# A change to a kernel

A Trainium2 kernel in Tile for eight cores. Each change is traced through the code before it is run; then its result is given, and at the end why.

## The inputs

From the reference program:

~~~python
D_MODEL = 1024
BATCH = 1
SEQ = 512
DEPTH = 2
N_MIXERS = 2
N_RET = (DEPTH + 1) // 2
N_FOX = DEPTH // 2
D_PLE = 256
D_FF = 2816
EPS = 1e-6
RET_DK = 256
RET_HEADS = D_MODEL // RET_DK
RET_DV = 2 * RET_DK
RET_CHUNK = 128
ROPE_BASE = 10000.0
RET_IN = RET_HEADS * (2 * RET_DK + 2 * RET_DV)
FOX_DH = 64
FOX_HEADS = D_MODEL // FOX_DH
FOX_BLOCK = 128
FOX_IN = 3 * FOX_HEADS * FOX_DH + FOX_HEADS
kernel_name = "hybrid_retention_forgetting_attention_macaron"
_drawn_inputs = setup_float32
def setup_float32(seed: int = 0) -> dict:
    key = jax.random.key(0)
    ks = jax.random.split(key, 14)
    f32 = jnp.float32
    nrm = lambda k, shape, fan: jax.random.normal(k, shape, f32) * (fan ** -0.5)
    return {
        "x": jax.random.normal(ks[0], (BATCH, SEQ, D_MODEL), f32),
        "p": jax.random.normal(ks[1], (DEPTH, BATCH, SEQ, D_PLE), f32),
        "norm_w": 1.0 + 0.02 * jax.random.normal(ks[2], (DEPTH, 4, D_MODEL), f32),
        "ffn_w_in": nrm(ks[3], (DEPTH, 2, D_MODEL, 2 * D_FF), D_MODEL),
        "ffn_w_out": nrm(ks[4], (DEPTH, 2, D_FF, D_MODEL), D_FF),
        "ret_w_in": nrm(ks[5], (N_RET, D_MODEL, RET_IN), D_MODEL),
        "ret_gn_w": 1.0 + 0.02 * jax.random.normal(ks[6], (N_RET, RET_HEADS, RET_DV), f32),
        "ret_w_out": nrm(ks[7], (N_RET, RET_HEADS * RET_DV, D_MODEL), RET_HEADS * RET_DV),
        "fox_w_in": nrm(ks[8], (N_FOX, D_MODEL, FOX_IN), D_MODEL),
        "fox_b_f": jax.random.uniform(ks[9], (N_FOX, FOX_HEADS), f32, 1.0, 4.0),
        "fox_w_out": nrm(ks[10], (N_FOX, D_MODEL, D_MODEL), D_MODEL),
        "ple_w_proj": nrm(ks[11], (DEPTH, D_PLE, D_MODEL), D_PLE),
        "ple_w_gate": nrm(ks[12], (DEPTH, D_MODEL, D_MODEL), D_MODEL),
        "final_norm_w": 1.0 + 0.02 * jax.random.normal(ks[13], (D_MODEL,), f32),
    }
def setup_float32(seed=0):
    import zlib
    import numpy as np
    out = dict(_drawn_inputs(seed))
    spreads = {}
    factors = {}
    for name, (base, spread) in spreads.items():
        noise = np.random.default_rng([zlib.crc32(name.encode()), seed]).standard_normal(out[name].shape)
        drawn = base * np.exp(spread * noise) if base else spread * noise
        out[name] = __import__('jax').numpy.asarray(drawn.astype(out[name].dtype))
    for name, factor in factors.items():
        out[name] = (out[name] * factor).astype(out[name].dtype)
    return out
def setup_inputs():
    return {k: jnp.asarray(v).astype(jnp.bfloat16) for k, v in setup_float32(0).items()}
~~~

## The kernel

This version passes the check below.

~~~python
import numpy as np
import ml_dtypes
import concourse.bass as bass
from concourse import mybir
F32 = mybir.dt.float32
BF = mybir.dt.bfloat16
I32 = mybir.dt.int32
AF = mybir.ActivationFunctionType
OP = mybir.AluOpType
AX = mybir.AxisListType
G = [list(range(8))]
NS = 4
T = 512 // NS
TL = T // 8
EPS = 1e-6
MAGIC = 0x5F3759DF
ALL = ("core_a", "core_b", "hbm")
def input_shard_spec():
    return {
        "ffn_w_out": (None, None, ALL, None),
        "ret_gn_w": (None, ("core_a", "core_b"), "hbm"),
        "ret_w_out": (None, ALL, None),
        "fox_b_f": (None, ALL),
        "fox_w_out": (None, ALL, None),
    }
def _tables():
    t = {}
    half = 128
    inv = (10000.0 ** (-np.arange(half, dtype=np.float32) / np.float32(half))).astype(np.float32)
    ang = (np.arange(512, dtype=np.float32)[None, :] * inv[:, None]).astype(np.float32)
    t["cos"] = np.cos(ang).astype(np.float32)
    t["sin"] = np.sin(ang).astype(np.float32)
    lg = np.log1p(-np.exp2(-5.0 - np.arange(4, dtype=np.float64)))
    x = np.arange(512)[None, :] - np.arange(128)[:, None]
    dec = np.where(x[None] >= 0, np.exp(lg[:, None, None] * np.maximum(x, 0)[None]), 0.0) / 16.0
    t["dec"] = np.repeat(dec, 2, axis=0).astype(np.float32)
    sel = np.zeros((8, 128, 8), np.float32)
    for c in range(8):
        sel[c, :, (c // 2) * 2:(c // 2) * 2 + 2] = 1.0
    t["sel"] = sel
    t["ident"] = np.eye(128, dtype=np.float32)
    t["tri"] = (np.arange(128)[:, None] <= np.arange(128)[None, :]).astype(np.float32)
    t["nmask"] = np.where(np.arange(128)[None, :] <= np.arange(128)[:, None], 0.0, -1e30).astype(np.float32)
    ep = np.zeros((128, 128), np.float32)
    rem = np.float32(EPS)
    for i in range(3):
        pc = rem.astype(ml_dtypes.bfloat16).astype(np.float32)
        ep[i] = pc
        rem = np.float32(rem - pc)
    t["eps"] = ep
    s6 = np.zeros((6, 2, 128), np.float32)
    s6[0:3, 0] = 1.0
    s6[3:6, 1] = 1.0
    t["sel6"] = s6
    return t
def kernel(tc, ins, outs):
    nc = tc.nc
    out = outs[0]
    tb = _tables()
    bf16 = ml_dtypes.bfloat16
    dr = {
        "cos": nc.inline_tensor(tb["cos"], name="t_cos"),
        "sin": nc.inline_tensor(tb["sin"], name="t_sin"),
        "dec": nc.inline_tensor(tb["dec"], name="t_dec"),
        "sel": nc.inline_tensor(tb["sel"], name="t_sel"),
        "identf": nc.inline_tensor(tb["ident"], name="t_identf"),
        "identb": nc.inline_tensor(tb["ident"].astype(bf16), name="t_identb"),
        "tri": nc.inline_tensor(tb["tri"], name="t_tri"),
        "nmask": nc.inline_tensor(tb["nmask"].astype(bf16), name="t_nmask"),
        "eps": nc.inline_tensor(tb["eps"].astype(bf16), name="t_eps"),
        "sel6": nc.inline_tensor(tb["sel6"].astype(bf16), name="t_sel6"),
    }
    import contextlib
    es = contextlib.ExitStack()
    with es:
        wp = es.enter_context(tc.sbuf_pool(name="wp", bufs=1))
        ap = es.enter_context(tc.sbuf_pool(name="ap", bufs=2))
        pp = es.enter_context(tc.psum_pool(name="pp", bufs=1))
        V, A, P, S = nc.vector, nc.scalar, nc.tensor, nc.sync
        ET = mybir.EngineType
        es.enter_context(tc.manual_schedule(engines={ET.PE, ET.Activation, ET.DVE, ET.Pool, ET.SP}))
        def wt(shape, dt, name, bufs=1):
            return wp.tile(shape, dt, name=name, bufs=bufs)
        xt = wt([128, 4, 1024], BF, "big", 3)
        xo = wt([NS * TL, 1024], BF, "xo")
        nw = wt([9, 1024], BF, "nw")
        identb = wt([128, 128], BF, "identb")
        for t in range(1):
            S.dma_start(out=xt[:, t, :], in_=ins["x"][0, 128 * t:128 * t + 128, :])
        pid = nc.sync.partition_id()
        warm = wt([128, 1], F32, "warm")
        V.memset(warm[:], 0.0)
        A.activation(warm[:], warm[:], AF.Tanh)
        A.dma_start(out=identb[:], in_=dr["identb"][:])
        A.dma_start(out=nw[0:8, :], in_=ins["norm_w"].rearrange("l n d -> (l n) d"))
        A.dma_start(out=nw[8:9, :], in_=ins["final_norm_w"].rearrange("(o d) -> o d", o=1))
        W = {}
        MB = 1 << 20
        queue = []
        key = [None]
        def ld(out, in_, nbytes):
            queue.append((out, in_, nbytes, key[0]))
        def need(k):
            last = max((i for i, q in enumerate(queue) if q[3] == k), default=-1)
            for _ in range(last + 1):
                o, i, n, _k = queue.pop(0)
                S.dma_start(out=o, in_=i)
        def pump(budget=None, after=None):
            while queue and (budget is None or budget > 0):
                o, i, n, _k = queue.pop(0)
                ins_ = S.dma_start(out=o, in_=i)
                if after is not None:
                    tc.add_manual_dep(ins_.ins, after.ins.name, mybir.DependencyInfo(
                        mybir.DependencyClass.Sync, mybir.DependencyReason.DATA), reason="load pacing")
                if budget is not None:
                    budget -= n
        def load_ffn(l, j, split=2):
            key[0] = ("ffn", l, j)
            wi = wt([128, 2, 8, 352], BF, "wi", 2)
            src = ins["ffn_w_in"][l, j].rearrange("(k p) f -> p k f", p=128)
            kk = 8 // split
            for i in range(split):
                for h in range(2):
                    ld(wi[:, h, kk * i:kk * i + kk, :],
                       src[:, kk * i:kk * i + kk, bass.ds(pid * 352 + 2816 * h, 352)], 0.69 * MB / split)
            wo = wt([128, 3, 1024], BF, "wo", 2)
            ld(wo[:, 0:2, :], ins["ffn_w_out"][l, j, 0:256, :].rearrange("(k p) d -> p k d", p=128), 0.5 * MB)
            ld(wo[0:96, 2, :], ins["ffn_w_out"][l, j, 256:352, :], 0.19 * MB)
            W["wi", l, j] = wi
            W["wo", l, j] = wo
        load_ffn(0, 0)
        for t in range(1, 4):
            queue.insert(3 + t, (xt[:, t, :], ins["x"][0, 128 * t:128 * t + 128, :], 0, None))
        def own(dst, src):
            S_ = src.rearrange("(s c i) d -> s c i d", s=NS, i=TL)
            for s in range(NS):
                ld(dst[s * TL:s * TL + TL, :], S_[s, bass.ds(pid, 1)].rearrange("o i d -> (o i) d"), 0)
        own(xo, ins["x"][0])
        pump()
        cos = wt([128, 512], F32, "cos")
        sin = wt([128, 512], F32, "sin")
        dec = wt([128, 512], F32, "dec")
        sel = wt([128, 8], F32, "sel")
        identf = wt([128, 128], F32, "identf")
        epsb = wt([128, 128], BF, "epsb")
        tri = wt([128, 128], F32, "tri")
        nmask = wt([128, 128], BF, "nmask")
        sel6 = wt([6, 2, 128], BF, "sel6")
        ld(epsb[:], dr["eps"][:], 0)
        key[0] = "ret"
        wr = wt([128, 8, 4, 256], BF, "big", 3)
        rs = ins["ret_w_in"][0].rearrange("(k p) f -> p k f", p=128)
        hd = pid // 2
        for k2 in range(2):
            ks = slice(4 * k2, 4 * k2 + 4)
            ld(wr[:, ks, 0, :], rs[:, ks, bass.ds(hd * 256, 256)], 0.25 * MB)
            ld(wr[:, ks, 1, :], rs[:, ks, bass.ds(hd * 256 + 1024, 256)], 0.25 * MB)
            ld(wr[:, ks, 2, :], rs[:, ks, bass.ds(pid * 256 + 2048, 256)], 0.25 * MB)
            ld(wr[:, ks, 3, :], rs[:, ks, bass.ds(pid * 256 + 4096, 256)], 0.25 * MB)
        ld(cos[:], dr["cos"][:], 0.25 * MB)
        ld(sin[:], dr["sin"][:], 0.25 * MB)
        ld(dec[:], dr["dec"][bass.ds(pid, 1)].rearrange("o p f -> (o p) f"), 0.25 * MB)
        ld(sel[:], dr["sel"][bass.ds(pid, 1)].rearrange("o p f -> (o p) f"), 0)
        ld(identf[:], dr["identf"][:], 0.06 * MB)
        gnw = wt([128, 2], BF, "gnw")
        for i in range(2):
            ld(gnw[:, i:i + 1], ins["ret_gn_w"][0, 0, 128 * i:128 * i + 128].rearrange("(p o) -> p o", o=1), 0)
        wro = wt([128, 2, 1024], BF, "wro")
        ld(wro[:], ins["ret_w_out"][0].rearrange("(k p) d -> p k d", p=128), 0.5 * MB)
        pump()
        load_ffn(0, 1)
        def load_ple(l):
            key[0] = ("ple", l)
            wpj = wt([128, 2, 1024], BF, "wpj")
            ld(wpj[:], ins["ple_w_proj"][l].rearrange("(k p) d -> p k d", p=128), 0.5 * MB)
            po = wt([NS * TL, 256], BF, "po")
            own(po, ins["p"][l, 0])
            wg = wt([128, 8, 1024], BF, "big", 3)
            src = ins["ple_w_gate"][l].rearrange("(k p) d -> p k d", p=128)
            for i in range(4):
                ld(wg[:, 2 * i:2 * i + 2, :], src[:, 2 * i:2 * i + 2, :], 0.5 * MB)
            W["wg", l] = wg
            W["wpj", l] = wpj
            W["po", l] = po
        load_ple(0)
        wf = wt([128, 8, 386], BF, "wf")
        wfo = wt([128, 1024], BF, "wfo")
        bfc = wt([128, 2], BF, "bfc")
        def load_fox():
            key[0] = "fox"
            fs = ins["fox_w_in"][0].rearrange("(k p) f -> p k f", p=128)
            for i in range(3):
                ld(wf[:, :, 128 * i:128 * i + 128], fs[:, :, bass.ds(pid * 128 + 1024 * i, 128)], 0.4 * MB)
            ld(wf[:, :, 384:386], fs[:, :, bass.ds(pid * 2 + 3072, 2)], 0.1 * MB)
            ld(wfo[:], ins["fox_w_out"][0], 0.25 * MB)
            ld(bfc[:], ins["fox_b_f"][0:1, :].to_broadcast([128, 2]), 0)
            ld(tri[:], dr["tri"][:], 0.06 * MB)
            ld(nmask[:], dr["nmask"][:], 0.03 * MB)
            ld(sel6[:], dr["sel6"][:], 0)
        onesb = wt([128, 128], BF, "onesb")
        V.memset(onesb[:], 1.0)
        onesk = wt([128, 128], BF, "onesk")
        V.memset(onesk[:], 1.0 / 1024)
        onesf = wt([128, 128], F32, "onesf")
        V.memset(onesf[:], 1.0)
        def psA():
            return pp.tile([128, 512], F32, name="psA", bufs=4)
        def psO():
            return pp.tile([128, 512], F32, name="psO", bufs=2)
        def psS():
            return pp.tile([128, 512], F32, name="psS", bufs=2)
        def tick(inst):
            pump(1, inst)
        def newton(out_ap, x, shape, tag, iters=2):
            y = ap.tile(shape, F32, name=f"ny{tag}")
            a = ap.tile(shape, F32, name=f"na{tag}")
            V.tensor_scalar(y[:].bitcast(I32), x.bitcast(I32), -0.5, float(MAGIC), op0=OP.mult, op1=OP.add)
            for it in range(iters):
                V.tensor_tensor(a[:], y[:], y[:], op=OP.mult)
                V.scalar_tensor_tensor(a[:], a[:], -0.5, x, op0=OP.mult, op1=OP.mult)
                V.scalar_tensor_tensor(out_ap if it == iters - 1 else y[:], a[:], 1.5, y[:], op0=OP.add, op1=OP.mult)
        nwT = wt([128, 9, 8], F32, "nwT")
        H = [wt([128, 8, TL], F32, f"h{s}") for s in range(NS)]
        ss0 = wt([128, 4], F32, "ss0")
        rst0 = wt([128, 4], F32, "rst0")
        x0T = [ap.tile([128, 8, T], BF, name="xc", bufs=4) for s in range(NS)]
        def start_x(s):
            sqj = ap.tile([128, 1024], BF, name="xa")
            A.activation(sqj[:], xt[:, s, :], AF.Square, accum_out=ss0[:, s:s + 1])
            if s == 0:
                pt = pp.tile([128, 8, 10], BF, name="psS", bufs=2)
                for k in range(8):
                    P.transpose(pt[:, k, 0:9], nw[:, 128 * k:128 * k + 128], identb[0:9, 0:9])
                V.tensor_copy(nwT[:], pt[:, :, 0:9].rearrange("p k n -> p n k"))
            sl = slice(s, s + 1)
            x = ap.tile([128, 1], F32, name="nx0")
            V.tensor_scalar(x[:], ss0[:, sl], 1.0 / 1024, EPS, op0=OP.mult, op1=OP.add)
            newton(rst0[:, sl], x[:], [128, 1], "t")
            xn = ap.tile([128, 1024], BF, name="xa")
            V.tensor_scalar(xn[:], xt[:, s, :], rst0[:, sl], None, op0=OP.mult)
            if s > 0:
                yield 0.0, 3.0, True
            px = pp.tile([128, 8, 128], BF, name="psA", bufs=4)
            for k in range(8):
                P.transpose(px[:, k, :], xn[:, 128 * k:128 * k + 128], identb[:])
            V.tensor_tensor(x0T[s][:, 0:4, :], px[:, 0:4, :],
                            nwT[:, 0, 0:4].unsqueeze(2).to_broadcast([128, 4, 128]), op=OP.mult)
            for k in range(4, 8):
                A.activation(x0T[s][:, k, :], px[:, k, :], AF.Copy, scale=nwT[:, 0, k:k + 1])
            yield 0.6, 0.8, False
        def start_h():
            ph = pp.tile([128, 8, NS * TL], BF, name="psS", bufs=2)
            for k in range(8):
                P.transpose(ph[:, k, :], xo[:, 128 * k:128 * k + 128], identb[0:NS * TL, 0:NS * TL])
            for s in range(NS):
                V.tensor_copy(H[s][:], ph[:, :, s * TL:s * TL + TL])
        class X0:
            def __init__(self, s):
                self.t = x0T[s]
            def mv(self, k):
                return self.t[:, k, :]
        class XG:
            def __init__(self, t):
                self.t = t
            def mv(self, k):
                return self.t[:, :, k, :]
            def flat(self):
                c = ap.tile([128, 8, T], BF, name="xc", bufs=4)
                A.copy(c[:].rearrange("p k (r t) -> p k r t", t=TL), self.t[:].rearrange("p r k t -> p k r t"))
                self.c = c
            def st(self, k):
                return self.c[:, k, :]
        X = [X0(s) for s in range(NS)]
        def norm(s, idx):
            h = H[s]
            sq = ap.tile([128, 8, TL], BF, name=f"sq{s}")
            A.activation(sq[:], h[:], AF.Square)
            hw = ap.tile([128, 8, TL], F32, name=f"hw{s}")
            V.tensor_tensor(hw[:], h[:], nwT[:, idx, :].unsqueeze(2).to_broadcast([128, 8, TL]), op=OP.mult)
            ps = psS()
            P.matmul(ps[:, 0:TL], epsb[:], onesb[:, 0:TL], start=True, stop=False)
            for k in range(8):
                P.matmul(ps[:, 0:TL], onesk[:], sq[:, k, :], start=False, stop=(k == 7))
            r = ap.tile([128, TL], F32, name=f"rstd{s}")
            newton(r[:], ps[:, 0:TL], [128, TL], f"s{s}")
            xn = ap.tile([128, 8, TL], BF, name=f"xn{s}")
            V.tensor_tensor(xn[:], hw[:], r[:].unsqueeze(1).to_broadcast([128, 8, TL]), op=OP.mult)
            return xn
        def norm_ag(s, idx):
            xg = ap.tile([128, 8, 8, TL], BF, name=f"xg{s}", bufs=1)
            with tc.collective(replica_groups=G, shared_outs=[xg[:]], sems=1, stream=f"s{s}") as cc:
                xn = norm(s, idx)
                (r,) = cc.sems
                inc = cc.remote_dma_broadcast_einops(
                    xg[:].rearrange("p r k t -> p r (k t)"), xn[:].rearrange("p k t -> p (k t)"),
                    remote_sem=r, repeat="R p f -> S p R f")
                cc.wait_inc(r, inc, acquire=[xg[:]])
            X[s] = XG(xg)
            yield 0.3, 5.0, False
        def out_proj(s, kts, scale):
            nk = len(kts)
            red = ap.tile([128, 8, TL], BF, name=f"red{s}")
            part = ap.tile([128, 8, 8, TL], BF, name=f"part{s}", bufs=1)
            pss = [psO(), psO()]
            for j0, j1 in ((0, max(1, nk - 1)), (max(1, nk - 1), nk)):
                for q in range(2):
                    for i in range(4):
                        for j in range(j0, j1):
                            w, m = kts[j]
                            P.matmul(pss[q][:, i * T:i * T + T], w(4 * q + i), m,
                                     start=(j == 0 and i == 0), stop=(j == nk - 1), skip_group_check=True)
            for q in range(2):
                dst = part[:, :, 4 * q:4 * q + 4, :].rearrange("p r k t -> p k r t")
                sv = pss[q][:].rearrange("p (k r t) -> p k r t", k=4, t=TL)
                if q == 0:
                    A.activation(dst, sv, AF.Copy, scale=scale)
                else:
                    ev = V.tensor_scalar(dst, sv, scale, None, op0=OP.mult)
            with tc.collective(replica_groups=G, shared_outs=[red[:]], shared_ins=[part[:]], sems=1, stream=f"s{s}") as cc:
                (r,) = cc.sems
                inc = cc.remote_dma_broadcast_einops(
                    red[:].rearrange("p k t -> p (k t)"), part[:].rearrange("p r k t -> p r (k t)"),
                    remote_sem=r, reduce="R p S f -> S p f", op=OP.add)
                cc.wait_inc(r, inc, acquire=[red[:]], acquire_for_writing=[part[:]])
            tick(ev)
            yield 8 * nk * 0.066, 4.8, True
            V.tensor_tensor(H[s][:], H[s][:], red[:], op=OP.add)
        def ffn(s, l, j):
            X_ = X[s]
            need(("ffn", l, j))
            wi, wo = W["wi", l, j], W["wo", l, j]
            hid = ap.tile([128, 3, T], BF, name="hid")
            for m in range(3):
                mm = 128 if m < 2 else 96
                pg = psA()
                for gu in range(2):
                    for k in range(8):
                        P.matmul(pg[0:mm, gu * T:gu * T + T], wi[:, gu, k, 128 * m:128 * m + mm], X_.mv(k),
                                 start=(k == 0), stop=(k == 7))
                th = ap.tile([128, T], F32, name="th")
                A.activation(th[0:mm, :], pg[0:mm, 0:T], AF.Tanh, scale=0.5)
                V.scalar_tensor_tensor(th[0:mm, :], th[0:mm, :], 1.0, pg[0:mm, 0:T], op0=OP.add, op1=OP.mult)
                ev = V.tensor_tensor(hid[0:mm, m, :], th[0:mm, :], pg[0:mm, T:2 * T], op=OP.mult)
                if m == 0:
                    tick(ev)
                yield 1.05, 0.0, False
            kts = []
            for m in range(3):
                mm = 128 if m < 2 else 96
                kts.append((lambda dt, m=m, mm=mm: wo[0:mm, m, 128 * dt:128 * dt + 128], hid[0:mm, m, :]))
            yield from out_proj(s, kts, 0.25)
        kT = wt([128, 2, 512], BF, "kT")
        vR = wt([128, 4, 256], BF, "vR")
        gnh = wt([128, 2], F32, "gnh")
        def ret(s):
            need("ret")
            X_ = X[s]
            c0 = s * T
            qT = ap.tile([128, 2, T], BF, name="qT")
            if s == 0:
                V.tensor_scalar(gnh[:], gnw[:], 0.5, None, op0=OP.mult)
            X_.flat()
            def rot(i, dst):
                p1 = psA()
                for hf in range(2):
                    for k in range(8):
                        P.matmul(p1[:, hf * T:hf * T + T], wr[:, k, i, 128 * hf:128 * hf + 128], X_.mv(k),
                                 start=(k == 0), stop=(k == 7))
                a = ap.tile([128, 2, T], F32, name="rota")
                b = ap.tile([128, 2, T], F32, name="rotb")
                pv = p1[:, 0:2 * T].rearrange("p (h t) -> p h t", t=T)
                V.tensor_tensor(a[:], pv, cos[:, c0:c0 + T].unsqueeze(1).to_broadcast([128, 2, T]), op=OP.mult)
                V.tensor_tensor(b[:], pv, sin[:, c0:c0 + T].unsqueeze(1).to_broadcast([128, 2, T]), op=OP.mult)
                V.tensor_tensor(dst[0], a[:, 0, :], b[:, 1, :], op=OP.subtract)
                V.tensor_tensor(dst[1], a[:, 1, :], b[:, 0, :], op=OP.add)
            rot(0, [qT[:, 0, :], qT[:, 1, :]])
            yield 1.05, 0.0, False
            rot(1, [kT[:, 0, c0:c0 + T], kT[:, 1, c0:c0 + T]])
            yield 1.05, 0.0, False
            pv = psA()
            for k in range(8):
                P.matmul(pv[:, 0:256], X_.st(k), wr[:, k, 2, :], start=(k == 0), stop=(k == 7))
            A.copy(vR[:, s, :], pv[:, 0:256])
            yield 1.05, 0.0, False
            gs = ap.tile([128, 2, T], F32, name="gs", bufs=4)
            pg = psA()
            for m in range(2):
                for k in range(8):
                    P.matmul(pg[:, m * T:m * T + T], wr[:, k, 3, 128 * m:128 * m + 128], X_.mv(k),
                             start=(k == 0), stop=(k == 7))
            pgv = pg[:, 0:2 * T].rearrange("p (h t) -> p h t", t=T)
            A.activation(gs[:], pgv, AF.Tanh, scale=0.5)
            ps = psA()
            for j in range(s + 1):
                kt = s - j
                for hf in range(2):
                    P.matmul(ps[:, j * T:j * T + T], kT[:, hf, 128 * kt:128 * kt + 128], qT[:, hf, :],
                             start=(hf == 0), stop=(hf == 1))
            sT = ap.tile([128, 4 * T], BF, name="sT")
            ev = V.tensor_tensor(sT[:, 0:T * (s + 1)], ps[:, 0:T * (s + 1)], dec[:, 0:T * (s + 1)], op=OP.mult)
            tick(ev)
            V.scalar_tensor_tensor(gs[:], gs[:], 1.0, pgv, op0=OP.add, op1=OP.mult)
            yield 1.05 + 0.13 * (s + 1), 0.8, False
            ssl = ap.tile([128, 1], F32, name=f"ssl{s}")
            ssa = ap.tile([128, 8, 1], F32, name=f"ssa{s}")
            po = psA()
            pov = po[:, 0:2 * T].rearrange("p (h t) -> p h t", t=T)
            sq = ap.tile([128, 2, T], BF, name="sqo")
            for m in range(2):
                for j in range(s + 1):
                    P.matmul(po[:, m * T:m * T + T], vR[:, s - j, 128 * m:128 * m + 128], sT[:, j * T:j * T + T],
                             start=(j == 0), stop=(j == s))
            A.activation(sq[:], pov, AF.Square)
            for m in range(2):
                V.scalar_tensor_tensor(gs[:, m, :], pov[:, m, :], gnh[:, m:m + 1], gs[:, m, :], op0=OP.mult, op1=OP.mult)
            yield 0.13 * (s + 1), 0.7, True
            with tc.collective(replica_groups=G, shared_outs=[ssa[:]], sems=1, stream=f"s{s}") as cc:
                pss = psS()
                for m in range(2):
                    P.matmul(pss[:, 0:1], sq[:, m, :], onesb[:, 0:1], start=(m == 0), stop=(m == 1))
                V.tensor_copy(ssl[:], pss[:, 0:1])
                (r,) = cc.sems
                inc = cc.remote_dma_broadcast_einops(ssa[:], ssl[:], remote_sem=r, repeat="R p f -> S p R f")
                cc.wait_inc(r, inc, acquire=[ssa[:]])
            yield 0.1, 3.2, True
            sm = ap.tile([128, 8], F32, name="ssm")
            V.tensor_tensor(sm[:], ssa[:].rearrange("p r o -> p (r o)"), sel[:], op=OP.mult)
            sp = ap.tile([128, 1], F32, name="ssp")
            V.tensor_reduce(sp[:], sm[:], axis=AX.X, op=OP.add)
            V.tensor_scalar(sp[:], sp[:], 1.0 / 512, EPS, op0=OP.mult, op1=OP.add)
            rr = ap.tile([128, 1], F32, name="rrr")
            newton(rr[:], sp[:], [128, 1], "r")
            yield 0.0, 2.3, True
            pb = psS()
            P.matmul(pb[:, 0:128], rr[:, 0:1].to_broadcast([128, 128]), identf[:], start=True, stop=True)
            y = ap.tile([128, 2, T], BF, name="yT")
            V.tensor_tensor(y[:], gs[:], pb[:, 0:T].unsqueeze(1).to_broadcast([128, 2, T]), op=OP.mult)
            yield 0.3, 0.6, True
            yield from out_proj(s, [(lambda dt, m=m: wro[:, m, 128 * dt:128 * dt + 128], y[:, m, :]) for m in range(2)], 1.0)
        fkT = wt([128, 512], BF, "fkT")
        fv = wt([128, 4, 128], BF, "fv")
        lf = wt([128, 4, 2], F32, "lf")
        pcs = wt([6, 512], BF, "pcs")
        def fox(s):
            need("fox")
            X_ = X[s]
            c0 = s * T
            n = T * (s + 1)
            X_.flat()
            qT = ap.tile([128, T], BF, name="fqT")
            pq = psA()
            for i in range(2):
                for k in range(8):
                    P.matmul(pq[:, i * T:i * T + T], wf[:, k, 128 * i:128 * i + 128], X_.mv(k),
                             start=(k == 0), stop=(k == 7))
            V.tensor_copy(qT[:], pq[:, 0:T])
            A.activation(fkT[:, c0:c0 + T], pq[:, T:2 * T], AF.Copy, scale=0.125)
            yield 1.05, 0.0, False
            z = ap.tile([128, 2], F32, name="fz")
            pv = psA()
            for k in range(8):
                P.matmul(pv[:, 0:130], X_.st(k), wf[:, k, 256:386], start=(k == 0), stop=(k == 7))
            V.tensor_tensor(z[:], pv[:, 128:130], bfc[:], op=OP.add)
            V.tensor_copy(fv[:, s, :], pv[:, 0:128])
            e = ap.tile([128, 2], F32, name="fe")
            V.scalar_tensor_tensor(e[:], z[:], -1.0, z[:], op0=OP.mult, op1=OP.min)
            A.activation(e[:], e[:], AF.Exp)
            yl = ap.tile([128, 2], F32, name="fyl")
            ex = ap.tile([128, 2], F32, name="fex")
            V.tensor_scalar(yl[:], e[:], -0.307, 1.0, op0=OP.mult, op1=OP.add)
            V.tensor_tensor(yl[:], yl[:], e[:], op=OP.mult)
            for it in range(2):
                A.activation(ex[:], yl[:], AF.Exp, scale=-1.0)
                V.scalar_tensor_tensor(ex[:], e[:], 1.0, ex[:], op0=OP.add, op1=OP.mult)
                V.scalar_tensor_tensor(yl[:], ex[:], -1.0, yl[:], op0=OP.add, op1=OP.add)
            V.scalar_tensor_tensor(lf[:, s, :], z[:], 0.0, yl[:], op0=OP.min, op1=OP.subtract)
            yield 0.53, 4.0, True
            pc = psS()
            for j in range(s + 1):
                P.matmul(pc[:, 0:2], tri[:] if j == s else onesf[:], lf[:, j, :], start=(j == 0), stop=(j == s))
            pt3 = ap.tile([128, 2, 3], BF, name="pt3")
            rem = ap.tile([128, 2], F32, name="frem")
            V.tensor_scalar(rem[:], pc[:, 0:2], -1.0, None, op0=OP.mult)
            for i in range(3):
                V.tensor_copy(pt3[:, :, i], rem[:])
                if i < 2:
                    V.tensor_tensor(rem[:], rem[:], pt3[:, :, i], op=OP.subtract)
            yield 0.3, 1.7, True
            pr = pp.tile([6, T], BF, name="psS", bufs=2)
            P.transpose(pr[:], pt3[:].rearrange("p h i -> p (h i)"), identb[:])
            V.tensor_copy(pcs[:, c0:c0 + T], pr[:])
            yield 0.1, 0.6, False
            pes = []
            for h in range(2):
                hs = slice(64 * h, 64 * h + 64)
                ps = psA()
                P.matmul(ps[:, 0:n], qT[hs, :], fkT[hs, 0:n], start=True, stop=False)
                P.matmul(ps[:, 0:n], sel6[:, h, :], pcs[:, 0:n], start=False, stop=False)
                P.matmul(ps[:, n - 128:n], identb[:], nmask[:], start=False, stop=True)
                mx = ap.tile([128, 1], F32, name="fmx")
                V.tensor_reduce(mx[:], ps[:, 0:n], axis=AX.X, op=OP.max, negate=True)
                pe = ap.tile([128, 512], BF, name="fpe", bufs=4)
                sm = ap.tile([128, 1], F32, name="fsm", bufs=4)
                A.activation(pe[:, 0:n], ps[:, 0:n], AF.Exp, bias=mx[:], accum_out=sm[:])
                pes.append((pe, sm))
            yield 0.3 + 0.27 * (s + 1), 1.5, False
            for pe, sm in pes:
                V.reciprocal(sm[:], sm[:])
                V.tensor_scalar(pe[:, 0:n], pe[:, 0:n], sm[:], None, op0=OP.mult)
            pts = []
            for h, (pe, sm) in enumerate(pes):
                pT = pp.tile([128, 4, 128], BF, name="psA", bufs=4)
                for j in range(s + 1):
                    P.transpose(pT[:, j, :], pe[:, 128 * j:128 * j + 128], identb[:])
                pTs = ap.tile([128, 4, 128], BF, name="fpT")
                if h == 0:
                    A.copy(pTs[:, 0:s + 1, :], pT[:, 0:s + 1, :])
                else:
                    ev = V.tensor_copy(pTs[:, 0:s + 1, :], pT[:, 0:s + 1, :])
                    tick(ev)
                pts.append(pTs)
            yield 0.13 * (s + 1), 0.6, False
            oT = ap.tile([128, T], BF, name="foT")
            po = psA()
            for h in range(2):
                hs = slice(64 * h, 64 * h + 64)
                for j in range(s + 1):
                    P.matmul(po[hs, 0:128], fv[:, j, hs], pts[h][:, j, :], start=(j == 0), stop=(j == s))
            V.tensor_copy(oT[:], po[:, 0:128])
            yield 0.13 * (s + 1), 0.5, False
            yield from out_proj(s, [(lambda dt: wfo[:, 128 * dt:128 * dt + 128], oT[:])], 1.0)
        proj = {}
        NT = NS * TL
        def ple_proj(l):
            need(("ple", l))
            pj = wt([128, 8, NT], F32, "pj")
            pT = ap.tile([128, 2, NT], BF, name="pTs")
            ps = pp.tile([128, 2, NT], BF, name="psS", bufs=2)
            for k in range(2):
                P.transpose(ps[:, k, :], W["po", l][:, 128 * k:128 * k + 128], identb[0:NT, 0:NT])
            V.tensor_copy(pT[:], ps[:])
            pm = psS()
            for m in range(8):
                for k in range(2):
                    P.matmul(pm[:, m * NT:(m + 1) * NT], W["wpj", l][:, k, 128 * m:128 * m + 128],
                             pT[:, k, :], start=(k == 0), stop=(k == 1))
            V.tensor_scalar(pj[:].rearrange("p m t -> p (m t)"), pm[:, 0:8 * NT], 0.5, None, op0=OP.mult)
            proj[l] = pj
        def ple(s, l):
            xn = norm(s, l * 4 + 3)
            yield 0.3, 2.9, True
            pg = psS()
            for m in range(8):
                for k in range(8):
                    P.matmul(pg[:, m * TL:m * TL + TL], W["wg", l][:, k, 128 * m:128 * m + 128], xn[:, k, :],
                             start=(k == 0), stop=(k == 7))
            th = ap.tile([128, 8, TL], F32, name="pth")
            A.activation(th[:], pg[:, 0:8 * TL].rearrange("p (m t) -> p m t", t=TL), AF.Tanh, scale=0.5)
            V.scalar_tensor_tensor(th[:], th[:], 1.0, proj[l][:, :, s * TL:s * TL + TL], op0=OP.add, op1=OP.mult)
            V.tensor_tensor(H[s][:], H[s][:], th[:], op=OP.add)
            yield 1.8, 0.8, True
        def final(s):
            yield from norm_ag(s, 8)
            fo = ap.tile([128, 1024], BF, name="xa")
            c = ap.tile([128, 8, T], BF, name="xc", bufs=4)
            for b in range(2):
                ks = slice(4 * b, 4 * b + 4)
                cv = c[:, ks, :].rearrange("p k (r t) -> p k r t", t=TL)
                xv = X[s].t[:, :, ks, :].rearrange("p r k t -> p k r t")
                if b == 0:
                    V.tensor_copy(cv, xv)
                else:
                    A.copy(cv, xv)
            for b in range(2):
                pf = pp.tile([128, 512], BF, name="psA", bufs=4)
                for k in range(4):
                    P.transpose(pf[:, 128 * k:128 * k + 128], c[:, 4 * b + k, :], identb[:])
                if b == 0:
                    A.copy(fo[:, 0:512], pf[:])
                else:
                    V.tensor_copy(fo[:, 512:1024], pf[:])
                S.dma_start(out=out[0, s * T:s * T + T, 512 * b:512 * b + 512], in_=fo[:, 512 * b:512 * b + 512])
            yield 1.0, 0.0, False
        done = set()
        def mark(s, name):
            done.add((s, name))
            if all((q, name) in done for q in range(NS)):
                if name == "ffn00":
                    load_ffn(1, 0)
                    load_fox()
                elif name == "ret":
                    ple_proj(0)
                    load_ple(1)
                elif name == "ffn01":
                    load_ffn(1, 1)
                elif name == "ple0":
                    ple_proj(1)
        def stream(s):
            if s > 0:
                yield 0.0, 4.0 * s - 2.0, True
            yield from start_x(s)
            if s == 1:
                start_h()
            for l in range(2):
                yield from ffn(s, l, 0)
                mark(s, f"ffn{l}0")
                yield from norm_ag(s, l * 4 + 1)
                yield from (ret if l == 0 else fox)(s)
                mark(s, "ret" if l == 0 else "fox")
                yield from norm_ag(s, l * 4 + 2)
                yield from ffn(s, l, 1)
                mark(s, f"ffn{l}1")
                yield from ple(s, l)
                mark(s, f"ple{l}")
                if l == 0:
                    yield from norm_ag(s, 4)
                else:
                    yield from final(s)
        gens = [stream(s) for s in range(NS)]
        ready = [0.0] * NS
        urgent = [False] * NS
        t, last = 0.0, 0
        live = set(range(NS))
        while live:
            t = max(t, min(ready[q] for q in live))
            s = min((q for q in live if ready[q] <= t), key=lambda q: (not urgent[q], q != last, q))
            if not urgent[s]:
                last = s
            try:
                d, lat, urgent[s] = next(gens[s])
                t += d
                ready[s] = t + lat
            except StopIteration:
                live.discard(s)
~~~

## The check

Each version is built for the chip and then run in the instruction-level simulator with its race detector on. The run must end, and the outputs must be finite and agree with the reference within bounds. A version can fail by a data race, a semaphore race, a deadlock, NaN or inf, wrong values, a read of memory that it has not written, or a refusal by the build. The simulator fills memory that was never written with NaN and refuses most reads of bytes that still belong to an earlier tile. Tile gives a tile its slot at its first write; tiles of one tag take their slots in the order in which the code first writes them, while other ready work may be reordered; a deadlock over slots is found when the kernel is built.

## Change 1, to the kernel above

~~~diff
--- before.py
+++ after.py
@@ -14,6 +14,7 @@
 TL = T // 8
 EPS = 1e-6
 MAGIC = 0x5F3759DF
+RK, RC1, RC2 = 0.37552075, -3.33440203, 4.99737122
 ALL = ("core_a", "core_b", "hbm")
 def input_shard_spec():
     return {
@@ -90,7 +91,7 @@
         pid = nc.sync.partition_id()
         warm = wt([128, 1], F32, "warm")
         V.memset(warm[:], 0.0)
-        A.activation(warm[:], warm[:], AF.Tanh)
+        A.activation(warm[:], warm[:], AF.Silu)
         A.dma_start(out=identb[:], in_=dr["identb"][:])
         A.dma_start(out=nw[0:8, :], in_=ins["norm_w"].rearrange("l n d -> (l n) d"))
         A.dma_start(out=nw[8:9, :], in_=ins["final_norm_w"].rearrange("(o d) -> o d", o=1))
@@ -211,14 +212,14 @@
             return pp.tile([128, 512], F32, name="psS", bufs=2)
         def tick(inst):
             pump(1, inst)
-        def newton(out_ap, x, shape, tag, iters=2):
+        def rsqrt(out_ap, x, shape, tag):
             y = ap.tile(shape, F32, name=f"ny{tag}")
             a = ap.tile(shape, F32, name=f"na{tag}")
             V.tensor_scalar(y[:].bitcast(I32), x.bitcast(I32), -0.5, float(MAGIC), op0=OP.mult, op1=OP.add)
-            for it in range(iters):
-                V.tensor_tensor(a[:], y[:], y[:], op=OP.mult)
-                V.scalar_tensor_tensor(a[:], a[:], -0.5, x, op0=OP.mult, op1=OP.mult)
-                V.scalar_tensor_tensor(out_ap if it == iters - 1 else y[:], a[:], 1.5, y[:], op0=OP.add, op1=OP.mult)
+            V.tensor_tensor(a[:], y[:], y[:], op=OP.mult)
+            V.tensor_tensor(a[:], a[:], x, op=OP.mult)
+            V.scalar_tensor_tensor(a[:], a[:], RC1, a[:], op0=OP.add, op1=OP.mult)
+            V.scalar_tensor_tensor(out_ap, a[:], RC2, y[:], op0=OP.add, op1=OP.mult)
         nwT = wt([128, 9, 8], F32, "nwT")
         H = [wt([128, 8, TL], F32, f"h{s}") for s in range(NS)]
         ss0 = wt([128, 4], F32, "ss0")
@@ -231,11 +232,11 @@
                 pt = pp.tile([128, 8, 10], BF, name="psS", bufs=2)
                 for k in range(8):
                     P.transpose(pt[:, k, 0:9], nw[:, 128 * k:128 * k + 128], identb[0:9, 0:9])
-                V.tensor_copy(nwT[:], pt[:, :, 0:9].rearrange("p k n -> p n k"))
+                V.tensor_scalar(nwT[:], pt[:, :, 0:9].rearrange("p k n -> p n k"), RK, None, op0=OP.mult)
             sl = slice(s, s + 1)
             x = ap.tile([128, 1], F32, name="nx0")
             V.tensor_scalar(x[:], ss0[:, sl], 1.0 / 1024, EPS, op0=OP.mult, op1=OP.add)
-            newton(rst0[:, sl], x[:], [128, 1], "t")
+            rsqrt(rst0[:, sl], x[:], [128, 1], "t")
             xn = ap.tile([128, 1024], BF, name="xa")
             V.tensor_scalar(xn[:], xt[:, s, :], rst0[:, sl], None, op0=OP.mult)
             if s > 0:
@@ -254,6 +255,8 @@
                 P.transpose(ph[:, k, :], xo[:, 128 * k:128 * k + 128], identb[0:NS * TL, 0:NS * TL])
             for s in range(NS):
                 V.tensor_copy(H[s][:], ph[:, :, s * TL:s * TL + TL])
+        done = set()
+        gate = [None] * NS
         class X0:
             def __init__(self, s):
                 self.t = x0T[s]
@@ -271,32 +274,37 @@
             def st(self, k):
                 return self.c[:, k, :]
         X = [X0(s) for s in range(NS)]
-        def norm(s, idx):
+        def norm_a(s, idx):
             h = H[s]
             sq = ap.tile([128, 8, TL], BF, name=f"sq{s}")
             A.activation(sq[:], h[:], AF.Square)
             hw = ap.tile([128, 8, TL], F32, name=f"hw{s}")
             V.tensor_tensor(hw[:], h[:], nwT[:, idx, :].unsqueeze(2).to_broadcast([128, 8, TL]), op=OP.mult)
+            return sq, hw
+        def norm_b(s, sq, hw):
             ps = psS()
             P.matmul(ps[:, 0:TL], epsb[:], onesb[:, 0:TL], start=True, stop=False)
             for k in range(8):
                 P.matmul(ps[:, 0:TL], onesk[:], sq[:, k, :], start=False, stop=(k == 7))
             r = ap.tile([128, TL], F32, name=f"rstd{s}")
-            newton(r[:], ps[:, 0:TL], [128, TL], f"s{s}")
+            rsqrt(r[:], ps[:, 0:TL], [128, TL], f"s{s}")
             xn = ap.tile([128, 8, TL], BF, name=f"xn{s}")
             V.tensor_tensor(xn[:], hw[:], r[:].unsqueeze(1).to_broadcast([128, 8, TL]), op=OP.mult)
             return xn
-        def norm_ag(s, idx):
+        def norm_ag(s, idx, after=None):
+            sq, hw = norm_a(s, idx)
+            yield 0.0, 0.6, True
             xg = ap.tile([128, 8, 8, TL], BF, name=f"xg{s}", bufs=1)
             with tc.collective(replica_groups=G, shared_outs=[xg[:]], sems=1, stream=f"s{s}") as cc:
-                xn = norm(s, idx)
+                xn = norm_b(s, sq, hw)
                 (r,) = cc.sems
                 inc = cc.remote_dma_broadcast_einops(
                     xg[:].rearrange("p r k t -> p r (k t)"), xn[:].rearrange("p k t -> p (k t)"),
                     remote_sem=r, repeat="R p f -> S p R f")
                 cc.wait_inc(r, inc, acquire=[xg[:]])
             X[s] = XG(xg)
-            yield 0.3, 5.0, False
+            gate[s] = after
+            yield 0.3, 4.5, False
         def out_proj(s, kts, scale):
             nk = len(kts)
             red = ap.tile([128, 8, TL], BF, name=f"red{s}")
@@ -312,10 +320,7 @@
             for q in range(2):
                 dst = part[:, :, 4 * q:4 * q + 4, :].rearrange("p r k t -> p k r t")
                 sv = pss[q][:].rearrange("p (k r t) -> p k r t", k=4, t=TL)
-                if q == 0:
-                    A.activation(dst, sv, AF.Copy, scale=scale)
-                else:
-                    ev = V.tensor_scalar(dst, sv, scale, None, op0=OP.mult)
+                ev = A.activation(dst, sv, AF.Copy, scale=scale)
             with tc.collective(replica_groups=G, shared_outs=[red[:]], shared_ins=[part[:]], sems=1, stream=f"s{s}") as cc:
                 (r,) = cc.sems
                 inc = cc.remote_dma_broadcast_einops(
@@ -329,7 +334,7 @@
             X_ = X[s]
             need(("ffn", l, j))
             wi, wo = W["wi", l, j], W["wo", l, j]
-            hid = ap.tile([128, 3, T], BF, name="hid")
+            hid = ap.tile([128, 3, T], BF, name=f"hid{s}", bufs=1)
             for m in range(3):
                 mm = 128 if m < 2 else 96
                 pg = psA()
@@ -338,8 +343,11 @@
                         P.matmul(pg[0:mm, gu * T:gu * T + T], wi[:, gu, k, 128 * m:128 * m + mm], X_.mv(k),
                                  start=(k == 0), stop=(k == 7))
                 th = ap.tile([128, T], F32, name="th")
-                A.activation(th[0:mm, :], pg[0:mm, 0:T], AF.Tanh, scale=0.5)
-                V.scalar_tensor_tensor(th[0:mm, :], th[0:mm, :], 1.0, pg[0:mm, 0:T], op0=OP.add, op1=OP.mult)
+                if l == 0:
+                    A.activation(th[0:mm, :], pg[0:mm, 0:T], AF.Silu)
+                else:
+                    A.activation(th[0:mm, :], pg[0:mm, 0:T], AF.Tanh, scale=0.5)
+                    V.scalar_tensor_tensor(th[0:mm, :], th[0:mm, :], 1.0, pg[0:mm, 0:T], op0=OP.add, op1=OP.mult)
                 ev = V.tensor_tensor(hid[0:mm, m, :], th[0:mm, :], pg[0:mm, T:2 * T], op=OP.mult)
                 if m == 0:
                     tick(ev)
@@ -348,7 +356,7 @@
             for m in range(3):
                 mm = 128 if m < 2 else 96
                 kts.append((lambda dt, m=m, mm=mm: wo[0:mm, m, 128 * dt:128 * dt + 128], hid[0:mm, m, :]))
-            yield from out_proj(s, kts, 0.25)
+            yield from out_proj(s, kts, 0.5 if l == 0 else 0.25)
         kT = wt([128, 2, 512], BF, "kT")
         vR = wt([128, 4, 256], BF, "vR")
         gnh = wt([128, 2], F32, "gnh")
@@ -356,9 +364,9 @@
             need("ret")
             X_ = X[s]
             c0 = s * T
-            qT = ap.tile([128, 2, T], BF, name="qT")
+            qT = ap.tile([128, 2, T], BF, name=f"qT{s}", bufs=1)
             if s == 0:
-                V.tensor_scalar(gnh[:], gnw[:], 0.5, None, op0=OP.mult)
+                V.tensor_scalar(gnh[:], gnw[:], RK, None, op0=OP.mult)
             X_.flat()
             def rot(i, dst):
                 p1 = psA()
@@ -381,31 +389,31 @@
             for k in range(8):
                 P.matmul(pv[:, 0:256], X_.st(k), wr[:, k, 2, :], start=(k == 0), stop=(k == 7))
             A.copy(vR[:, s, :], pv[:, 0:256])
+            done.add((s, "kv"))
             yield 1.05, 0.0, False
-            gs = ap.tile([128, 2, T], F32, name="gs", bufs=4)
+            gs = ap.tile([128, 2, T], F32, name=f"gs{s}", bufs=1)
             pg = psA()
             for m in range(2):
                 for k in range(8):
                     P.matmul(pg[:, m * T:m * T + T], wr[:, k, 3, 128 * m:128 * m + 128], X_.mv(k),
                              start=(k == 0), stop=(k == 7))
             pgv = pg[:, 0:2 * T].rearrange("p (h t) -> p h t", t=T)
-            A.activation(gs[:], pgv, AF.Tanh, scale=0.5)
+            A.activation(gs[:], pgv, AF.Silu)
             ps = psA()
             for j in range(s + 1):
                 kt = s - j
                 for hf in range(2):
                     P.matmul(ps[:, j * T:j * T + T], kT[:, hf, 128 * kt:128 * kt + 128], qT[:, hf, :],
                              start=(hf == 0), stop=(hf == 1))
-            sT = ap.tile([128, 4 * T], BF, name="sT")
+            sT = ap.tile([128, 4 * T], BF, name=f"sT{s}", bufs=1)
             ev = V.tensor_tensor(sT[:, 0:T * (s + 1)], ps[:, 0:T * (s + 1)], dec[:, 0:T * (s + 1)], op=OP.mult)
             tick(ev)
-            V.scalar_tensor_tensor(gs[:], gs[:], 1.0, pgv, op0=OP.add, op1=OP.mult)
             yield 1.05 + 0.13 * (s + 1), 0.8, False
             ssl = ap.tile([128, 1], F32, name=f"ssl{s}")
             ssa = ap.tile([128, 8, 1], F32, name=f"ssa{s}")
             po = psA()
             pov = po[:, 0:2 * T].rearrange("p (h t) -> p h t", t=T)
-            sq = ap.tile([128, 2, T], BF, name="sqo")
+            sq = ap.tile([128, 2, T], BF, name=f"sqo{s}", bufs=1)
             for m in range(2):
                 for j in range(s + 1):
                     P.matmul(po[:, m * T:m * T + T], vR[:, s - j, 128 * m:128 * m + 128], sT[:, j * T:j * T + T],
@@ -429,11 +437,11 @@
             V.tensor_reduce(sp[:], sm[:], axis=AX.X, op=OP.add)
             V.tensor_scalar(sp[:], sp[:], 1.0 / 512, EPS, op0=OP.mult, op1=OP.add)
             rr = ap.tile([128, 1], F32, name="rrr")
-            newton(rr[:], sp[:], [128, 1], "r")
+            rsqrt(rr[:], sp[:], [128, 1], "r")
             yield 0.0, 2.3, True
             pb = psS()
             P.matmul(pb[:, 0:128], rr[:, 0:1].to_broadcast([128, 128]), identf[:], start=True, stop=True)
-            y = ap.tile([128, 2, T], BF, name="yT")
+            y = ap.tile([128, 2, T], BF, name=f"yT{s}", bufs=1)
             V.tensor_tensor(y[:], gs[:], pb[:, 0:T].unsqueeze(1).to_broadcast([128, 2, T]), op=OP.mult)
             yield 0.3, 0.6, True
             yield from out_proj(s, [(lambda dt, m=m: wro[:, m, 128 * dt:128 * dt + 128], y[:, m, :]) for m in range(2)], 1.0)
@@ -447,7 +455,7 @@
             c0 = s * T
             n = T * (s + 1)
             X_.flat()
-            qT = ap.tile([128, T], BF, name="fqT")
+            qT = ap.tile([128, T], BF, name=f"fqT{s}", bufs=1)
             pq = psA()
             for i in range(2):
                 for k in range(8):
@@ -474,11 +482,12 @@
                 V.scalar_tensor_tensor(ex[:], e[:], 1.0, ex[:], op0=OP.add, op1=OP.mult)
                 V.scalar_tensor_tensor(yl[:], ex[:], -1.0, yl[:], op0=OP.add, op1=OP.add)
             V.scalar_tensor_tensor(lf[:, s, :], z[:], 0.0, yl[:], op0=OP.min, op1=OP.subtract)
+            done.add((s, "lf"))
             yield 0.53, 4.0, True
             pc = psS()
             for j in range(s + 1):
                 P.matmul(pc[:, 0:2], tri[:] if j == s else onesf[:], lf[:, j, :], start=(j == 0), stop=(j == s))
-            pt3 = ap.tile([128, 2, 3], BF, name="pt3")
+            pt3 = ap.tile([128, 2, 3], BF, name=f"pt3{s}", bufs=1)
             rem = ap.tile([128, 2], F32, name="frem")
             V.tensor_scalar(rem[:], pc[:, 0:2], -1.0, None, op0=OP.mult)
             for i in range(3):
@@ -489,6 +498,8 @@
             pr = pp.tile([6, T], BF, name="psS", bufs=2)
             P.transpose(pr[:], pt3[:].rearrange("p h i -> p (h i)"), identb[:])
             V.tensor_copy(pcs[:, c0:c0 + T], pr[:])
+            done.add((s, "pcs"))
+            gate[s] = (s - 1, "pcs")
             yield 0.1, 0.6, False
             pes = []
             for h in range(2):
@@ -499,8 +510,8 @@
                 P.matmul(ps[:, n - 128:n], identb[:], nmask[:], start=False, stop=True)
                 mx = ap.tile([128, 1], F32, name="fmx")
                 V.tensor_reduce(mx[:], ps[:, 0:n], axis=AX.X, op=OP.max, negate=True)
-                pe = ap.tile([128, 512], BF, name="fpe", bufs=4)
-                sm = ap.tile([128, 1], F32, name="fsm", bufs=4)
+                pe = ap.tile([128, 512], BF, name=f"fpe{s}", bufs=2)
+                sm = ap.tile([128, 1], F32, name=f"fsm{s}", bufs=2)
                 A.activation(pe[:, 0:n], ps[:, 0:n], AF.Exp, bias=mx[:], accum_out=sm[:])
                 pes.append((pe, sm))
             yield 0.3 + 0.27 * (s + 1), 1.5, False
@@ -512,7 +523,7 @@
                 pT = pp.tile([128, 4, 128], BF, name="psA", bufs=4)
                 for j in range(s + 1):
                     P.transpose(pT[:, j, :], pe[:, 128 * j:128 * j + 128], identb[:])
-                pTs = ap.tile([128, 4, 128], BF, name="fpT")
+                pTs = ap.tile([128, 4, 128], BF, name=f"fpT{s}", bufs=2)
                 if h == 0:
                     A.copy(pTs[:, 0:s + 1, :], pT[:, 0:s + 1, :])
                 else:
@@ -520,7 +531,7 @@
                     tick(ev)
                 pts.append(pTs)
             yield 0.13 * (s + 1), 0.6, False
-            oT = ap.tile([128, T], BF, name="foT")
+            oT = ap.tile([128, T], BF, name=f"foT{s}", bufs=1)
             po = psA()
             for h in range(2):
                 hs = slice(64 * h, 64 * h + 64)
@@ -547,8 +558,10 @@
             V.tensor_scalar(pj[:].rearrange("p m t -> p (m t)"), pm[:, 0:8 * NT], 0.5, None, op0=OP.mult)
             proj[l] = pj
         def ple(s, l):
-            xn = norm(s, l * 4 + 3)
-            yield 0.3, 2.9, True
+            sq, hw = norm_a(s, l * 4 + 3)
+            yield 0.0, 0.6, True
+            xn = norm_b(s, sq, hw)
+            yield 0.3, 2.0, True
             pg = psS()
             for m in range(8):
                 for k in range(8):
@@ -581,8 +594,9 @@
                     V.tensor_copy(fo[:, 512:1024], pf[:])
                 S.dma_start(out=out[0, s * T:s * T + T, 512 * b:512 * b + 512], in_=fo[:, 512 * b:512 * b + 512])
             yield 1.0, 0.0, False
-        done = set()
+        stage = [0] * NS
         def mark(s, name):
+            stage[s] += 1
             done.add((s, name))
             if all((q, name) in done for q in range(NS)):
                 if name == "ffn00":
@@ -604,7 +618,7 @@
             for l in range(2):
                 yield from ffn(s, l, 0)
                 mark(s, f"ffn{l}0")
-                yield from norm_ag(s, l * 4 + 1)
+                yield from norm_ag(s, l * 4 + 1, (s - 1, "kv" if l == 0 else "lf"))
                 yield from (ret if l == 0 else fox)(s)
                 mark(s, "ret" if l == 0 else "fox")
                 yield from norm_ag(s, l * 4 + 2)
@@ -622,13 +636,18 @@
         t, last = 0.0, 0
         live = set(range(NS))
         while live:
-            t = max(t, min(ready[q] for q in live))
-            s = min((q for q in live if ready[q] <= t), key=lambda q: (not urgent[q], q != last, q))
+            able = [q for q in live if gate[q] is None or gate[q][0] < 0 or gate[q] in done]
+            t = max(t, min(ready[q] for q in able))
+            s = min((q for q in able if ready[q] <= t),
+                    key=lambda q: (not urgent[q], q != last, stage[q], q))
+            gate[s] = None
             if not urgent[s]:
                 last = s
             try:
                 d, lat, urgent[s] = next(gens[s])
                 t += d
                 ready[s] = t + lat
+                if lat > 4.0:
+                    last = -1
             except StopIteration:
                 live.discard(s)
~~~

### Trace

1. The hunks, in the diff's order:
- Constants `RK, RC1, RC2`; the warm activation becomes Silu.
- `newton` becomes `rsqrt`: tags `ny*`, `na*`, one cubic step, no final factor.
- `nwT` (9 rows) is scaled by `RK`.
- `done` moves up; `gate` is new.
- `norm` splits into `norm_a`/`norm_b`; `norm_ag` gets a yield and `after`.
- `out_proj`: both halves of `part` are evacuated by ScalarE.
- `ffn`: `hid{s}`, Silu for l=0, scale 0.5 or 0.25.
- `ret`: per-stream `qT`, `gs`, `sT`, `sqo`, `yT`; `gnh` by `RK`; mark "kv"; Silu gate.
- `fox`: per-stream tags; marks "lf", "pcs"; gate on "pcs".
- `ple` split; `stage`; the scheduling loop.

2. Does `rsqrt` compute the right number? With c = x·y², the code forms `(c+RC1)*c`, then `(…+RC2)*y`. At c=1 this is 1 − 3.33440 + 4.99737 = 2.66297, and 2.66297 × 0.37552 = 1.0000. The slope times RK is 0.37552 × (2 − 3.3344) = −0.501, and the second derivative 0.751; c^(−1/2) has −0.5 and 0.75. The result is therefore rsqrt/RK, with a residual of third order in a starting error of a few percent.

3. Is RK restored once for every caller? `start_x` leaves `rst0` unscaled and multiplies by `nwT[:, 0, …]` on both the VectorE and ScalarE halves. `norm_a` multiplies by `nwT[:, idx, :]` for idx 1 to 8, the final norm included. `ret` has `rr` unscaled and `gnh = gnw*RK`. Each has it exactly once.

4. Gating factors. Old FFN: (1+tanh(g/2))·g·u = 2·silu·u, times 0.25. New l=0: silu·u times 0.5, equal; l=1 keeps the old pair. Old `ret`: 2·silu(g) with 0.5·gnw; new: silu with RK·gnw, where RK belongs to `rr`. The 0.5 is rightly gone. Silu and Tanh alternate in layer 0; the Trainium skill's ScalarE page says a function missing from the active set gives a wrong result without a fault, but that a compiler pass puts a load before every activation that needs one.

5. Operand legality. `V.tensor_tensor(a, a, x)` with x in PSUM has one PSUM input; the Trainium skill's PSUM page permits at most one. The in-place `a` is elementwise at the same address. `nwT` is an fp32 SBUF write from a bf16 PSUM view. `A.activation(dst, sv, …)` reads fp32 PSUM and writes bf16 SBUF. `ev` is now the q=1 activation, bound before `tick(ev)`.

6. Who writes before the moved reads? `gnh` is written in `ret(0)`. `ret(s)` starts only after `gate[s] = (s-1, "kv")` is in `done`, so stream 0 precedes. Scores of stream s read `kT[:, :, 0:c0+128]`, and its later matmuls into `po` read `vR[:, 0..s]`; "kv" is added after `rot(1)` and `A.copy(vR…)`. For fox, `lf[:, j]` with j ≤ s is covered by "lf"; `fkT` and `fv` are written before that mark. `pcs[:, 0:n]` is covered by the second gate, set before the yield preceding the scores. `gs` is now written by one activation and read by VectorE a step later in the same tile.

7. Can `able` be empty? Stream 0's gates have index −1 and are always able. Stream s waits only on s−1, whose marks persist after it ends. The minimum is never over an empty set.

8. Can the new order reach `proj[0]` before `ple_proj(0)`, which runs when all four have finished `ret`? Running the loop by hand: at t=0.6 stream 0 is ready at 1.4, stream 1 at 2.6, stream 2 at 6.6, stream 3 at 10.6. Stream 0 issues its first FFN output at 6.1; stream 3 issues its own at 23.9 and marks `ffn00` near 28.7. Stream 0 marks "kv" at 27.35, stream 3 near 43.5. Stream 0 leaves `ret` near 45.6, stream 3 issues its output projection at 55.7 and marks `ret` near 60.5. Stream 0's second FFN output goes out near 57.5, resumes near 62.3, then waits 0.6 and 2.0, reaching `proj[0]` near 65. The key exists by about 4 units. `load_ffn(1, 0)` and `load_fox` run at 28.7, well ahead of use. `load_ffn(1, 1)` waits on all `ffn01` and `ple_proj(1)` on all `ple0`, while stream 0 after its own `ple0` still has a gather, an FFN and fox ahead of it.

9. Slots. `hid{s}`, `qT{s}`, `sT{s}`, `yT{s}` with one buffer are reused, if at all, by the same stream after its earlier reads were issued. `fpe{s}`, `fsm{s}`, `fpT{s}` have two for two heads. `rrr` is shared, two buffers, and held over a yield: streams 1 and 2 hold it together (45.0 to 47.6, 45.6 to 48.2), and stream 3 takes it at 50.4, after both reads. `xc` has four; each `flat` comes after that stream's own first FFN. No PSUM tile crosses a yield; psA 4, psO 2, psS 2 fill eight banks as before.

10. Space, in bytes per partition with 32-byte padding. `wp`: `big` 49152, `wi` 22528, `wo` 12288, everything else 42304; total 126272. `ap`: `xc`+`xa` 12288, start and norm tags 9920, `xg`, `red`, `part` 18432, `hid`+`th` 4096, `ret` 19264, fox 19200, `pTs`+`pth` 1536; total 84736. The sum is 211008. The limit per the Trainium skill's SBUF page is 224 − 16 KiB, about 208 KiB. It fits with about 1,800 bytes to spare, which is thin.

11. Collectives. `norm_a` is outside, but `norm_b`, the broadcast and `wait_inc(… acquire=[xg[:]])` stay inside, on the stream's own name. Every core runs the same host loop, so the order matches across cores. `H[s]` is not written between the two halves, since the add precedes `norm_a` in the same generator.

12. Weighing: no step found a fault. The riskiest new access is fox's read of `pcs[:, 0:n]`, closed by `gate[s] = (s - 1, "pcs")`. The remaining doubts are the SBUF margin of about 1,800 bytes and the hand-run order for `proj[0]`. The forecast is a pass.

Verdict before the run: it passes the check (chance of passing: 85 in 100).

### Result

The version passed the check.

## Why change 1 passed

A near version deadlocked:

~~~text
concourse.bass_interp.DeadlockException: Deadlock detected!
Tile fqT_3127 (needed by I-3145, InstTensorCopy from kernel.py::460) is waiting for a slot of tag 'fqT' (without tag= or offset=, a tile's tag is its name) of pool 'ap' (bufs=2); all of that tag's slots are held by fqT_2976, fqT_3049.
If the tiles on a line above must be live at the same time, raise bufs= for their tag or give some of them another tag.
Core 0, ins I-3146, InstActivation from kernel.py::461 deadlocked waiting for instruction I-3145, InstTensorCopy from kernel.py::460 to complete in instruction I-3146
[cut]
~~~

From that version to this one (the hunks that bear on the fault; 17 others are left out):

~~~diff
--- before.py
+++ after.py
@@ -452,5 +456,5 @@
             n = T * (s + 1)
             X_.flat()
-            qT = ap.tile([128, T], BF, name="fqT")
+            qT = ap.tile([128, T], BF, name=f"fqT{s}", bufs=1)
             pq = psA()
             for i in range(2):
~~~

The easiest place to break is fox's query tile. `qT` is written by `V.tensor_copy(qT[:], pq[:, 0:T])`. Its last reads are the score matmuls, which come after `yield 0.53, 4.0, True` and `yield 0.3, 1.7, True`, when other streams may issue.

In the near version all streams share tag 'fqT' with two slots. The message shows fqT_2976 and fqT_3049 holding both while fqT_3127 waits at I-3145, an InstTensorCopy. The following InstActivation fits the `fkT` copy.

The rest is likely, since the message names only this pair. The holders' scores also read `pcs`, whose `pt3` and `pr` copies are VectorE work. Under `tc.manual_schedule` that work is emitted after the blocked copy, so the release stands behind the wait.

The rule comes from the message: tiles of one tag that must be live together need enough slots or other tags. `name=f"fqT{s}", bufs=1` meets it, because a stream runs fox once and four streams have four tags. The gates alone do not ensure it: `(s - 1, "lf")` can admit a third stream before the first stream's scores.

The old kernel also had two 'fqT' slots and passed, so presumably its issue order spared it; that order was not run by hand, and the hunks that set the near version's order are not printed. The deadlock arises at build, so nothing reaches a chip.

The trace in hindsight. Step 9 decided it, but only partly. It closed `qT{s}` and `hid{s}` by same-stream reuse without naming `fqT{s}` or the order of VectorE work behind a blocked copy.

Step 8 is false in several times. The first is "marks `ffn00` near 28.7", repeated for the loads that run at that mark. Stream 3 is ready at 28.70, but stream 1's `rot(0)` runs from 28.53 to 29.58, so the mark falls at 29.58. "Resumes near 62.3" and "reaching `proj[0]` near 65" leave out the same kind of wait: stream 0 is ready at 62.35 but must wait for an FFN step of stream 1 to end, and later steps of streams 1 and 2 put its read of `proj[0]` at 66.85. The margin is therefore larger than the stated 4 units, and the conclusion of step 8 stands.

Recounted as right: the constants in step 2, the 27.35, 43.5, 45.6 and 55.7 in step 8, the `rrr` windows in step 9, and step 10's 126272 and 84736.

The pass settles the two doubts of step 12, the thin space margin and the order before `proj[0]`.

To carry over. When a scheduling change lets several streams interleave, count per tag how many tiles stay live across yields, and check whether the work that frees a slot is issued behind the write that waits for it on the same engine.
